# A change to a kernel

A Trainium2 kernel in Tile. Each change is traced through the code before it is run; then its result is given, and at the end why.

## The inputs

From the reference program:

~~~python
D_MODEL = 1024
BATCH = 1
SEQ = 1024
DEPTH = 2
N_A_LAYERS = DEPTH // 2
N_B_LAYERS = DEPTH - N_A_LAYERS
D_FF = 4 * D_MODEL
A_HEADS = 4
A_QK_DIM = D_MODEL // (2 * A_HEADS)
A_V_DIM = D_MODEL // A_HEADS
A_CHUNK = 64
A_Q_COLS = A_HEADS * A_QK_DIM
A_V_COLS = A_HEADS * A_V_DIM
A_IN_COLS = 2 * A_Q_COLS + 2 * A_V_COLS + 2 * A_HEADS
B_HEADS = 8
B_HEAD_DIM = D_MODEL // (2 * B_HEADS)
B_V_DIM = 2 * B_HEAD_DIM
B_Q_COLS = B_HEADS * 2 * B_HEAD_DIM
B_K_COLS = B_HEADS * 2 * B_HEAD_DIM
B_KV_COLS = B_K_COLS + B_HEADS * B_V_DIM
Q_BLOCK = 128
ROPE_THETA = 500000.0
ROPE_DIM = B_HEAD_DIM // 4
NORM_EPS = 1e-6
SUBLN_EPS = 1e-5
kernel_name = "yoco_mlstm_diffattn_hybrid"
~~~

The reference program's inputs, by name, type and shape:

~~~text
x: float32 [1, 1024, 1024]
c: float32 [1, 1024]
positions: int32 [1, 1024]
ada_w: float32 [2, 1024, 6144]
ada_b: float32 [2, 6144]
norm_mix_g: float32 [2, 1024]
norm_mlp_g: float32 [2, 1024]
mlp_w_up: float32 [2, 1024, 4096]
mlp_w_down: float32 [2, 4096, 1024]
mlstm_w_in: float32 [1, 1024, 3080]
mlstm_b_gates: float32 [1, 2, 4]
mlstm_head_g: float32 [1, 1024]
mlstm_w_out: float32 [1, 1024, 1024]
kv_norm_g: float32 [1024]
kv_ada_w: float32 [1024, 2048]
kv_ada_b: float32 [2048]
kv_w: float32 [1024, 2048]
diff_w_q: float32 [1, 1024, 1024]
diff_lambda: float32 [1, 4, 64]
diff_subln_g: float32 [1, 128]
diff_w_out: float32 [1, 1024, 1024]
final_norm_g: float32 [1024]
~~~

## The kernel

This version passes the check below. Parts that the changes do not touch are left out, as marked.

~~~python
import math
from contextlib import ExitStack
import concourse.bass as bass
import concourse.tile as tile
from concourse import mybir
from concourse._compat import with_exitstack
F32 = mybir.dt.float32
F32R = mybir.dt.float32r
I32 = mybir.dt.int32
AF = mybir.ActivationFunctionType
ALU = mybir.AluOpType
AX = mybir.AxisListType
PSUM = bass.MemoryType.PSUM
DRAM = bass.MemoryType.DRAM
P = 128
T = 1024
D = 1024
NB = D // P
HT = 512
AH, DK, DV = 4, 128, 256
VW = DV + 2
NC = T // P
BH, BD, BV = 8, 64, 128
FFG = (6, 6, 5, 5, 5, 5)
AHEAD = 1
WPRI = 300
LN_EXP = "natural_log_exp_and_others"
NG = 2 * AH
EPS = 1e-6
SUB_EPS = 1e-5
LAM_INIT = 0.8 - 0.6 * math.exp(-0.3 * (2 - 1))
BIG = 1e30
V_ADAB, V_KVB, V_NMIX, V_NMLP, V_KVN, V_FIN, V_HEAD, V_SUB, V_FREQ = 0, 96, 112, 128, 144, 152, 160, 168, 169
NVEC = 170
C_ID, C_TRI, C_LO, C_HI, C_LAST, C_ONE, C_CAUS, C_NEG = range(8)
@with_exitstack
def tile_yoco(ctx: ExitStack, tc: tile.TileContext, x, c, pos, cst, vec, bg, lp, ada,
              w_in, w_v0, w_v, w_o, w_mo, w_kv, w_vb, w_q, w_do, w_up, w_dn, out, stop=None):
    nc = tc.nc
    pe, act, dve, sp = nc.tensor, nc.scalar, nc.vector, nc.sync
    cp = ctx.enter_context(tc.tile_pool(name="cp", bufs=1))
    rawp = ctx.enter_context(tc.tile_pool(name="rawp", bufs=3))
    wp = ctx.enter_context(tc.tile_pool(name="wp", bufs=3))
    dr = ctx.enter_context(tc.tile_pool(name="dr", bufs=1, space=DRAM))
    pools = {}
    def gps():
        return pools["g"].tile([P, HT], F32, tag="g", name="gps")
    def nps():
        return pools["n"].tile([P, HT], F32, tag="n", name="nps")
    def ctile(shape, name, dt=F32):
        return cp.tile(shape, dt, tag=name, name=name)
    def f32(ap):
        return ap.bitcast(F32)
    silp = ExitStack()
    sil = silp.enter_context(tc.tile_pool(name="silp", bufs=1, side="right")).tile([P, D], F32, tag="sil", name="sil")
    sp.dma_start(out=sil, in_=c.partition_broadcast(P))
    vc = ctile([P, NVEC], "vc")
    sp.dma_start(out=vc, in_=vec)
    cs = ctile([P, 8, P], "cs")
    ident, one = cs[:, C_ID], cs[:, C_ONE]
    identr = ctile([P, P], "identr", F32R)
    negr = ctile([P, P], "negr", F32R)
    epsc = ctile([P, 1], "epsc")
    dve.memset(epsc, EPS)
    yh = ctile([P, 2, NB, HT], "yh", F32R)
    yl = ctile([P, 2, NB, HT], "yl", F32R)
    acc = [ctile([P, HT], f"acc{h}") for h in range(2)]
    mod = ctile([P, 112], "mod")
    acol = ctile([P, 5, NB], "acol")
    tdr = dr.tile([2, 8, T], F32, tag="tdr", name="tdr")
    xdr = dr.tile([P, 2, NB, HT], F32, tag="xdr", name="xdr")
    kdr = dr.tile([2, 2 * BH, BD, T], F32, tag="kdr", name="kdr")
    qdr = dr.tile([2 * BH, 2, BD, T], F32, tag="qdr", name="qdr")
    odr = dr.tile([2, 6, P, HT], F32, tag="odr", name="odr")
    vdr = dr.tile([BH, P, NC, BV], F32, tag="vdr", name="vdr")
    def silu(dst, src, tmp):
        act.activation(tmp, src, AF.Sigmoid)
        dve.tensor_tensor(out=dst, in0=src, in1=tmp, op=ALU.mult)
    stmp = rawp.tile([P, D], F32, tag="raw", name="stmp")
    silu(sil, sil, stmp)
    with ExitStack() as ph:
        rp = ph.enter_context(tc.tile_pool(name="rp", bufs=1))
        w = T // 16
        pi = rp.tile([P, w], I32, tag="pi", name="pi")
        sp.dma_start(out=pi, in_=pos.rearrange("(c t) -> c t", t=w).partition_broadcast(8))
        ang = rp.tile([P, w], F32, tag="ang", name="ang")
        cos = rp.tile([P, w], F32, tag="cos", name="cos")
        sin = rp.tile([P, w], F32, tag="sin", name="sin")
        dve.tensor_copy(out=ang, in_=pi)
        dve.tensor_scalar(out=ang, in0=ang, scalar1=vc[:, V_FREQ:V_FREQ + 1], scalar2=None, op0=ALU.mult)
        MAGIC = 12582912.0
# ... lines 92 to 109 left out
    def ada_bias(n):
        dve.tensor_tensor(out=mod[:, n - 7:n + 1], in0=mod[:, n - 7:n + 1],
                          in1=vc[:, V_ADAB + n - 7:V_ADAB + n + 1], op=ALU.add)
    def ada_tile(n):
        r = rawp.tile([P, D], F32, tag="raw", name="adar")
        sp.dma_start(out=r, in_=ada[n])
        dve.tensor_tensor_reduce(r, r, sil, 1.0, 0.0, ALU.mult, ALU.add, mod[:, n:n + 1])
    pend = [n for n in range(16, 48)] + [n for n in range(96, 112)] + [n for n in range(48, 96)]
    def bgwork(k=1):
        for _ in range(k):
            if pend:
                n = pend.pop(0)
                ada_tile(n)
                if n % 8 == 7:
                    ada_bias(n)
    def mcol(l, which, nb):
        return mod[:, l * 48 + which * 8 + nb:l * 48 + which * 8 + nb + 1]
    def scale_cols(slot, sc0, g0):
        dve.scalar_tensor_tensor(acol[:, slot, :], mod[:, sc0:sc0 + 8], 1.0, vc[:, g0:g0 + 8], ALU.add, ALU.mult)
    def split(ph, pl, src):
        act.copy(out=ph, in_=src)
        dve.tensor_tensor(out=pl, in0=src, in1=f32(ph), op=ALU.subtract)
    def wload(src, shape, nbg=1):
        with tc.high_priority(offset=WPRI):
            r = rawp.tile(shape, F32, tag="raw", name="wraw")
            sp.dma_start(out=r, in_=src)
            h = wp.tile(shape, F32R, tag="wh", name="wh")
            l = wp.tile(shape, F32R, tag="wl", name="wl")
            split(h, l, r)
        bgwork(nbg)
        return h, l
    def mm3(ps, wh, wl, a, b, first, last):
        pe.matmul(ps, lhsT=wh, rhs=a, start=first, stop=False)
        pe.matmul(ps, lhsT=wh, rhs=b, start=False, stop=False)
        pe.matmul(ps, lhsT=wl, rhs=a, start=False, stop=last)
    def gemm(srcs, nk, ah, al, consume, nbg=1, halves=(0, 1), first=2, merged=False, hooks=None, pre=None,
             after=None, joint=False):
        sizes = [first]
        while sum(sizes) < len(srcs):
            sizes.append(min(2, len(srcs) - sum(sizes)))
        groups = [list(range(sum(sizes[:i]), sum(sizes[:i + 1]))) for i in range(len(sizes))]
        def load(g):
            return [wload(srcs[i], [P, nk, P], nbg(i) if callable(nbg) else nbg) for i in g]
        nxt = pre or load(groups[0])
        for gi, g in enumerate(groups):
            ws, n = nxt, len(g)
            if hooks and gi in hooks:
                hooks[gi]()
            if merged and gi == 0:
                passes = [[(h, i) for h in halves for i in range(n)]]
            else:
                passes = [[(halves[0], i) for i in range(n)]]
                if len(halves) == 1 and gi:
                    passes = [[(halves[0], i)] for i in range(n)]
                elif len(halves) == 2:
                    if gi == 0:
                        passes += [[(halves[1], i) for i in range(min(2, n))]] + [[(halves[1], i)] for i in range(2, n)]
                    else:
                        passes += [[(halves[1], i)] for i in range(n)]
            held = {}
            for pi, cells in enumerate(passes):
                for c in cells:
                    held[c] = gps()
                for k in range(nk):
                    for h, i in cells:
                        mm3(held[h, i], ws[i][0][:, k], ws[i][1][:, k], ah(h, k), al(h, k), k == 0, k == nk - 1)
                    if k == 0 and pi == 0 and gi + 1 < len(groups):
                        nxt = load(groups[gi + 1])
                for h in halves:
                    if joint and gi == 0 and (h, 0) in held and (h, 1) not in held:
                        continue
                    idx = sorted(i for hh, i in held if hh == h)
                    if idx:
                        consume(g[idx[0]], h, [held.pop((h, i)) for i in idx])
                        if after and idx[-1] == n - 1 and (gi, h) in after:
                            after[gi, h]()
    def yhk(half, k):
        return yh[:, half, k]
    def ylk(half, k):
        return yl[:, half, k]
    def token_steps(src, w, consume, nbg=1, hook=None):
        ws = [wload(src[j], [P, 4, w], nbg) for j in range(2)]
        for tb in range(NC):
            ps = gps()[:, :w]
            half, o = tb // 4, (tb % 4) * P
            for k in range(NB):
                wh, wl = ws[k // 4]
                a, b = yh[:, half, k, o:o + P], yl[:, half, k, o:o + P]
                pe.matmul(ps, lhsT=a, rhs=wh[:, k % 4], start=k == 0, stop=False)
                pe.matmul(ps, lhsT=a, rhs=wl[:, k % 4], start=False, stop=False)
                pe.matmul(ps, lhsT=b, rhs=wh[:, k % 4], start=False, stop=k == NB - 1)
                if k % 2:
                    yield
            consume(tb, ps)
            if tb == 3 and hook:
                hook()
    def token_major(*args, **kw):
        for _ in token_steps(*args, **kw):
            pass
    def sumsq(np_, src, half, first):
        if first:
            act.activation(acc[half], src, AF.Square)
        else:
            s = np_.tile([P, HT], F32, tag="s", name="sq")
            act.activation(s, src, AF.Square)
            dve.tensor_tensor(out=acc[half], in0=acc[half], in1=s, op=ALU.add)
    def rstd_of(np_, half, ps=None):
# ... lines 217 to 219 left out
        v = np_.tile([P, HT], F32, tag="s", name="nv")
        q = np_.tile([P, HT], F32, tag="s", name="nq")
        r = np_.tile([P, HT], F32, tag=f"rb{half}", name="rb", bufs=1)
        act.activation(r, ps, AF.Ln, bias=epsc, scale=1.0 / D)
# ... lines 224 to 229 left out
    def modulate1(np_, xt, rb, half, k, a, b, on_act=False):
        z = np_.tile([P, HT], F32, tag="s", name="z")
        dve.tensor_tensor(out=z, in0=xt[:, half, k], in1=rb, op=ALU.mult)
        act.activation(yh[:, half, k], z, AF.Identity, bias=b, scale=a)
        if on_act:
            act.activation(z, z, AF.Identity, bias=b, scale=a)
        else:
            dve.tensor_scalar(out=z, in0=z, scalar1=a, scalar2=b, op0=ALU.mult, op1=ALU.add)
        dve.tensor_tensor(out=yl[:, half, k], in0=z, in1=f32(yh[:, half, k]), op=ALU.subtract)
    def modulate(np_, xt, rb, half, slot, shift):
        for k in range(NB):
            modulate1(np_, xt, rb, half, k, acol[:, slot, k:k + 1], shift(k), k % 2 == 1)
    def rstd_small(lp2, d1, n):
        r = lp2.tile([P, n], F32, tag="r", name="r")
        w2 = lp2.tile([P, n], F32, tag="w2", name="w2")
        act.activation(r, d1, AF.Ln)
        act.activation(r, r, AF.Exp, scale=-0.5)
        dve.tensor_tensor(out=w2, in0=r, in1=r, op=ALU.mult)
        dve.scalar_tensor_tensor(w2, w2, -0.5, d1, ALU.mult, ALU.mult)
        dve.scalar_tensor_tensor(r, w2, 1.5, r, ALU.add, ALU.mult)
        return r
    def load_x(xt, src):
        for half in range(2):
            for k in range(0, NB, 4):
                sp.dma_start(out=xt[:, half, k:k + 4], in_=src[:, half, k:k + 4])
    def finish(xt):
        for half in range(2):
            sp.dma_start(out=out[:, half], in_=xt[:, half])
    start = ExitStack()
    xp = start.enter_context(tc.tile_pool(name="xp", bufs=1, side="right"))
    np_ = start.enter_context(tc.tile_pool(name="np0", bufs=4, side="right"))
    pools["g"] = start.enter_context(tc.tile_pool(name="pg0", bufs=4, space=PSUM))
    pools["n"] = start.enter_context(tc.tile_pool(name="pn0", bufs=2, space=PSUM))
    xt = xp.tile([P, 2, NB, HT], F32, tag="x", name="x")
    with ExitStack() as ph:
        ap0 = ph.enter_context(tc.tile_pool(name="ap0", bufs=8))
        def ada_pair(k):
            for n in (k, 8 + k):
                r = ap0.tile([P, D], F32, tag="r", name="adar")
                sp.dma_start(out=r, in_=ada[n])
                dve.tensor_tensor_reduce(r, r, sil, 1.0, 0.0, ALU.mult, ALU.add, mod[:, n:n + 1])
            dve.tensor_tensor(out=mod[:, k:k + 9:8], in0=mod[:, k:k + 9:8],
                              in1=vc[:, V_ADAB + k:V_ADAB + k + 9:8], op=ALU.add)
            dve.scalar_tensor_tensor(acol[:, 0, k:k + 1], mod[:, 8 + k:9 + k], 1.0, vc[:, V_NMIX + k:V_NMIX + k + 1],
                                     ALU.add, ALU.mult)
        def norm0(half):
            ps = nps()
            for k in range(NB):
                q = np_.tile([P, HT], F32, tag="s", name="sq")
                act.activation(q, xt[:, half, k], AF.Square)
                pe.matmul(ps, lhsT=one, rhs=q, start=k == 0, stop=k == NB - 1)
            return rstd_of(np_, half, ps)
        for k in range(3):
            ada_pair(k)
        for k in range(0, NB, 4):
            sp.dma_start(out=xt[:, 0, k:k + 4], in_=x[:, 0, k:k + 4])
        sp.dma_start(out=cs, in_=cst)
        pre = [wload(w_in[n], [P, NB, P], 0) for n in range(2)]
        for k in range(0, NB, 4):
            sp.dma_start(out=xt[:, 1, k:k + 4], in_=x[:, 1, k:k + 4])
        act.copy(out=identr, in_=ident)
        act.copy(out=negr, in_=cs[:, C_NEG])
# ... lines 292 to 298 left out
    mp = mps.enter_context(tc.tile_pool(name="mp", bufs=1))
    qT = mp.tile([P, AH, T], F32, tag="qT", name="qT")
    kT = mp.tile([P, AH, T], F32, tag="kT", name="kT")
    gt = mp.tile([P, NC, NG], F32, tag="gt", name="gt")
    bgt = mp.tile([P, NG], F32, tag="bgt", name="bgt")
    sp.dma_start(out=bgt, in_=bg.partition_broadcast(P))
    with start:
        def qk_out(g, half, pss):
            for i, ps in enumerate(pss):
                nb = g + i
                if nb < AH:
                    act.copy(out=qT[:, nb, half * HT:half * HT + HT], in_=ps)
                else:
                    act.mul(out=kT[:, nb - AH, half * HT:half * HT + HT], in_=ps, mul=float(DK ** -0.5))
# ... lines 313 to 315 left out
    vp = vps.enter_context(tc.tile_pool(name="vp", bufs=1, side="right"))
    va = vp.tile([P, NC, AH, VW], F32, tag="va", name="va")
    dve.memset(va[:, :, :, DV:], 1.0)
    def transposed(half, psum):
        for vb in range(NB):
            ps = psum(vb)
            h, v0 = vb // 2, (vb % 2) * P
            for q in range(4):
                pe.transpose(ps[:, q * P:(q + 1) * P], va[:, half * 4 + q, h, v0:v0 + P], ident)
            g = vc[:, V_HEAD + vb:V_HEAD + vb + 1]
            act.mul(out=yh[:, half, vb], in_=ps, mul=g)
            dve.scalar_tensor_tensor(yl[:, half, vb], ps, g, f32(yh[:, half, vb]), ALU.mult, ALU.subtract)
    with ExitStack() as ph:
        pools["g"] = ph.enter_context(tc.tile_pool(name="pg1", bufs=3, space=PSUM))
        pm = ph.enter_context(tc.tile_pool(name="pm", bufs=1, space=PSUM))
        def v_out(h):
            off = NG if h == 0 else 0
            def f(tb, ps):
                act.copy(out=va[:, tb, h, 0:DV], in_=ps[:, off:])
                if h == 0:
                    dve.tensor_tensor(out=gt[:, tb], in0=ps[:, 0:NG], in1=bgt, op=ALU.add)
            return f
        token_major(w_v0, DV + NG, v_out(0))
        def small(name):
            return mp.tile([P, NC, AH], F32, tag=name, name=name)
# ... lines 341 to 353 left out
        m, fp, nb0, fe, ml, u, mm, b0, me, wsx, wold, em = [
            small(n) for n in ("m", "fp", "nb0", "fe", "ml", "u", "mm", "b0", "me", "wsx", "wold", "em")]
        def flat(t):
            return t.rearrange("p c h -> p (c h)")
        with ExitStack() as ph1:
            trp = ph1.enter_context(tc.tile_pool(name="tr", bufs=1))
            rows = trp.tile([AH, 3, T], F32, tag="rows", name="rows")
            for j, src in enumerate((ic, lf)):
                for half in range(2):
                    ps = pm.tile([P, HT], F32, tag="mb", name="rps")
# ... lines 364 to 367 left out
            ps = pm.tile([P, HT], F32, tag="mb", name="mps")
# ... lines 369 to 371 left out
        lp2 = ph.enter_context(tc.tile_pool(name="lp2", bufs=2))
        ps = pm.tile([P, HT], F32, tag="mb", name="mps")
        for j, (sel, src) in enumerate(((C_TRI, lf), (C_LO, lf), (C_HI, lf), (C_LAST, m))):
            pe.matmul(ps[:, j * 32:j * 32 + 32], lhsT=cs[:, sel], rhs=flat(src), start=True, stop=True)
        for j, dst in enumerate((fp, nb0, fe, ml)):
            dve.tensor_copy(out=flat(dst), in_=ps[:, j * 32:j * 32 + 32])
        dve.tensor_tensor(out=mm, in0=m, in1=fp, op=ALU.subtract)
# ... lines 379 to 387 left out
        def recurrence(h):
            C = None
            for half in range(2):
# ... lines 391 to 393 left out
                mb = pm.tile([P, 4, P], F32, tag="mb", name="mb")
                for q in range(4):
                    pe.transpose(mb[:, q], mm[:, half * 4 + q, h:h + 1].to_broadcast([P, P]), ident)
                wi = lp2.tile([P, 4, P], F32, tag="wi", name="wi")
                dve.tensor_tensor(out=wi, in0=mb, in1=cs[:, C_CAUS:C_CAUS + 1].to_broadcast([P, 4, P]), op=ALU.add)
                qs = lp2.tile([P, 4, P], F32, tag="qs", name="qs")
# ... lines 400 to 406 left out
                sps = pm.tile([P, 4, P], F32, tag="s", name="sps")
# ... lines 408 to 410 left out
                kps = pm.tile([P, 4, P], F32, tag="k", name="kps")
                for q in range(4):
                    pe.transpose(kps[:, q], kT[:, h, tsl[q]], ident)
                kw = lp2.tile([P, 4, P], F32, tag="kw", name="kw")
                dve.tensor_tensor(out=kw, in0=kps, in1=wsx[:, chs, h].unsqueeze(2).to_broadcast([P, 4, P]), op=ALU.mult)
                ss = lp2.tile([P, 4], F32, tag="ss", name="ss")
                for q in range(4):
                    ch = half * 4 + q
                    ps = pm.tile([P, HT], F32, tag="h", name="hps")[:, :VW]
# ... lines 420 to 422 left out
                    if ch < NC - 1:
                        Cn = lp2.tile([P, VW], F32, tag="C", name="C")
                        st = pm.tile([P, HT], F32, tag="st", name="stps")[:, :VW]
# ... lines 426 to 430 left out
                        C = Cn
                    act.copy(out=va[:, ch, h], in_=ps)
                    jk = lp2.tile([P, DV], F32, tag="jk", name="jk", bufs=1)
                    act.activation(jk, va[:, ch, h, 0:DV], AF.Square, accum_out=ss[:, q:q + 1])
                den = va[:, chs, h, DV]
                d1 = lp2.tile([P, 4], F32, tag="d1", name="d1")
# ... lines 437 to 445 left out
        def o_out(h):
            def f(tb, ps):
                s = lp2.tile([P, DV], F32, tag="os", name="os")
                sig[0] = act.activation(s, ps, AF.Sigmoid)
                dve.tensor_tensor(out=va[:, tb, h, 0:DV], in0=va[:, tb, h, 0:DV], in1=s, op=ALU.mult)
            return f
# ... lines 452 to 456 left out
        for h in range(AH):
            token_major(w_o[h], DV, o_out(h),
                        hook=(lambda: transposed(0, lambda vb: pm.tile([P, HT], F32, tag="mb" if vb % 2 else "s", name="tps")))
# ... lines 460 to 463 left out
    def residual(np_, xt, gcol, norm):
        def f(g, half, pss):
            for i, ps in enumerate(pss):
                nb = g + i
                dve.scalar_tensor_tensor(xt[:, half, nb], ps, gcol(nb), xt[:, half, nb], ALU.mult, ALU.add)
                if norm:
                    sumsq(np_, xt[:, half, nb], half, nb == 0)
        return f
    def mlp_norm(np_, l, xt, slot, half=0):
        def f():
            rb = rstd_of(np_, half)
            modulate(np_, xt, rb, half, slot, lambda k: mcol(l, 3, k))
        return f
    def mlp(np_, l, xt, slot, nbg, hook, before=None):
        mlp_norm(np_, l, xt, slot, 1)()
        with ExitStack() as ph:
            hp = ph.enter_context(tc.tile_pool(name=f"hp{l}", bufs=1))
            hh = hp.tile([P, 2, max(FFG), HT], F32R, tag="hh", name="hh")
            hl = hp.tile([P, 2, max(FFG), HT], F32R, tag="hl", name="hl")
            f0, d0 = 0, 0
            for gi, n in enumerate(FFG):
                def up_out(g, half, pss):
                    for i, ps in enumerate(pss):
                        j = g + i
                        r = np_.tile([P, HT], F32, tag="s", name="r")
                        act.activation(r, ps, AF.Relu)
                        act.activation(hh[:, half, j], r, AF.Square)
                        dve.tensor_tensor(out=r, in0=r, in1=r, op=ALU.mult)
                        dve.tensor_tensor(out=hl[:, half, j], in0=r, in1=f32(hh[:, half, j]), op=ALU.subtract)
# ... lines 493 to 506 left out
    def resident(ph, name):
        xp = ph.enter_context(tc.tile_pool(name="xp" + name, bufs=1))
        np_ = ph.enter_context(tc.tile_pool(name="np" + name, bufs=4))
        pools["g"] = ph.enter_context(tc.tile_pool(name="pg" + name, bufs=4, space=PSUM))
        pools["n"] = ph.enter_context(tc.tile_pool(name="pn" + name, bufs=3, space=PSUM))
        return xp.tile([P, 2, NB, HT], F32, tag="x", name="x"), np_
    l0 = ExitStack()
    xt, np_ = resident(l0, "1")
    def project0(half, hooks):
        gemm([w_mo[n] for n in range(8)], NB, yhk, ylk, residual(np_, xt, lambda nb: mcol(0, 2, nb), True), 0, (half,),
             hooks=hooks)
# ... lines 518 to 530 left out
    def q_norm(half):
        def f():
            kvn[half] = rstd_of(np_, half)
            modulate(np_, xt, kvn[half], half, 3, lambda k: mcol(1, 0, k))
            sp.dma_start(out=xdr[:, half], in_=xt[:, half])
        return f
# ... lines 537 to 546 left out
    scr = rps.enter_context(tc.tile_pool(name="scr", bufs=2, side="right"))
    cos = scr.tile([P, T], F32, tag="cos", name="cos", bufs=1)
    sin = scr.tile([P, T], F32, tag="sin", name="sin", bufs=1)
    for j, t in enumerate((cos, sin)):
        sp.dma_start(out=t, in_=tdr[j].partition_broadcast(16))
    def rope_out(dst, scale):
        def f(g, half, pss):
            tsl = slice(half * HT, half * HT + HT)
            def store(nb, src, sc):
                h = scr.tile([P, HT], F32R, tag="sh", name="sh")
                l = scr.tile([P, HT], F32R, tag="sl", name="sl")
                if sc != 1.0:
                    act.mul(out=h, in_=src, mul=sc)
                    dve.scalar_tensor_tensor(l, src, sc, f32(h), ALU.mult, ALU.subtract)
                else:
                    split(h, l, src)
                for s, t in ((0, h), (1, l)):
                    sp.dma_start(out=dst(s)[:, nb * 8:nb * 8 + 8, tsl], in_=f32(t))
            if g == 0:
                a, b = pss[:2]
                r1 = scr.tile([P, HT], F32, tag="r1", name="r1", bufs=1)
                r2 = scr.tile([P, HT], F32, tag="r2", name="r2", bufs=1)
                t = scr.tile([P, HT], F32, tag="t", name="t", bufs=1)
# ... lines 570 to 583 left out
    def v_store(cc, scr):
        def f(tb, ps):
            v = scr.tile([P, 2, BV], F32, tag="sv", name="sv")
            act.copy(out=v, in_=ps.rearrange("p (h v) -> p h v", h=2))
            for j in range(2):
                sp.dma_start(out=vdr[2 * cc + j, :, tb], in_=v[:, j])
        return f
# ... lines 591 to 593 left out
    def kv_norm(half):
        return lambda: modulate(np_, xt, kvn[half], half, 2, lambda k: mod[:, 96 + k:97 + k])
# ... lines 596 to 602 left out
    gsub = ctile([P, 1], "gsub")
    with ExitStack() as ph:
        lamp = ph.enter_context(tc.tile_pool(name="lamp", bufs=1))
        lpt = lamp.tile([P, 4, BD], F32, tag="lpt", name="lpt")
        sp.dma_start(out=lpt, in_=lp.partition_broadcast(P))
        lam = lamp.tile([P, 2], F32, tag="lam", name="lam")
# ... lines 609 to 615 left out
    with ExitStack() as ph:
        kp = ph.enter_context(tc.tile_pool(name="kp", bufs=2))
        ap_ = ph.enter_context(tc.tile_pool(name="ap", bufs=2))
        psc = ph.enter_context(tc.tile_pool(name="psc", bufs=2, space=PSUM))
        pt = ph.enter_context(tc.tile_pool(name="pt", bufs=3, space=PSUM))
        pools["g"] = ph.enter_context(tc.tile_pool(name="pf", bufs=1, space=PSUM))
        heads, units = {}, {}
        def load(h):
            ka, kb, qs = [], [], []
            for f in range(2):
                g = 2 * h + f
                a = kp.tile([P, T], F32R, tag=f"ka{f}", name="ka")
                b = kp.tile([P, T], F32R, tag=f"kb{f}", name="kb")
                q = kp.tile([P, T], F32R, tag=f"q{f}", name="q")
                sp.dma_start(out=f32(q), in_=qdr[g].rearrange("s d t -> (s d) t"))
                for s, t in ((0, a), (1, b)):
                    for dup in range(2):
                        sp.dma_start(out=f32(t[dup * BD:dup * BD + BD]), in_=kdr[s, g])
                ka.append(a)
                kb.append(b)
                qs.append(q)
            heads[h] = dict(ka=ka, kb=kb, qs=qs)
        def load_v(h):
            v = heads[h]["v"] = kp.tile([P, NC, BV], F32, tag="v", name="v")
            sp.dma_start(out=v, in_=vdr[h])
        def scores(h, qb):
            H = heads[h]
            n = qb + 1
            if qb % 4 == 0:
                H["ls"] = ap_.tile([P, 2, 4], F32, tag="ls", name="ls", bufs=4)
            ls, pp = H["ls"], []
            both = psc.tile([P, 2, HT], F32, tag="sc", name="sc") if n <= 4 else None
            mx = ap_.tile([P, 2], F32, tag="mx", name="mx", bufs=4)
            for f in range(2):
                ps = both[:, f] if n <= 4 else psc.tile([P, T], F32, tag="sc", name="sc")
                lq = H["qs"][f][:, qb * P:qb * P + P]
                for k0 in range(0, n * P, HT):
                    k1 = min(n * P, k0 + HT)
                    last = k1 == n * P
                    pe.matmul(ps[:, k0:k1], lhsT=lq, rhs=H["ka"][f][:, k0:k1], start=True, stop=False)
                    pe.matmul(ps[:, k0:k1], lhsT=lq, rhs=H["kb"][f][:, k0:k1], start=False, stop=not last)
                pe.matmul(ps[:, n * P - P:n * P], lhsT=identr, rhs=negr, start=False, stop=True)
                if n > 4:
                    dve.tensor_reduce(out=mx[:, f:f + 1], in_=ps[:, 0:n * P], axis=AX.X, op=ALU.max, negate=True)
                elif f == 1:
                    dve.tensor_reduce(out=mx, in_=both[:, :, 0:n * P], axis=AX.X, op=ALU.max, negate=True)
                pp.append(ps)
            pf = [ap_.tile([P, T], F32, tag=f"p{f}", name="pf", bufs=AHEAD + 1) for f in range(2)]
            for f in range(2):
                act.activation(pf[f][:, 0:n * P], pp[f][:, 0:n * P], AF.Exp, bias=mx[:, f:f + 1],
                               accum_out=ls[:, f, qb % 4:qb % 4 + 1])
            units[h, qb] = pf, ls
        def combine(h, qb):
            H = heads[h]
            n, j = qb + 1, qb % 4
            (p0, p1), ls = units.pop((h, qb))
            cc = ap_.tile([P, 1], F32, tag="cc", name="cc", bufs=4)
            dve.reciprocal(cc, ls[:, 1, j:j + 1])
            dve.scalar_tensor_tensor(cc, ls[:, 0, j:j + 1], nlam, cc, ALU.mult, ALU.mult)
            dve.scalar_tensor_tensor(p0[:, 0:n * P], p1[:, 0:n * P], cc, p0[:, 0:n * P], ALU.mult, ALU.add)
            at = ap_.tile([P, NC, P], F32, tag="at", name="at")
            for k0 in range(0, n, 4):
                k1 = min(n, k0 + 4)
                ps = pt.tile([P, 4, P], F32, tag="tp", name="tps")
                for k in range(k0, k1):
                    pe.transpose(ps[:, k - k0], p0[:, k * P:k * P + P], ident)
                act.copy(out=at[:, k0:k1], in_=ps[:, 0:k1 - k0])
            units[h, qb] = at, ls
        def values(h, qb):
            H = heads[h]
            n, j = qb + 1, qb % 4
            at, ls = units.pop((h, qb))
            if j == 0:
                H["o"] = ap_.tile([P, 4, BV], F32, tag="o32", name="o32")
                H["ss"] = ap_.tile([P, 4], F32, tag="ss", name="ss", bufs=3)
            ps = pt.tile([P, HT], F32, tag="tp", name="ops")[:, 0:BV]
            for k in range(n):
                pe.matmul(ps, lhsT=at[:, k], rhs=H["v"][:, k], start=k == 0, stop=k == n - 1)
            act.copy(out=H["o"][:, j], in_=ps)
            sq = ap_.tile([P, BV], F32, tag="sq", name="sq")
            act.activation(sq, H["o"][:, j], AF.Square, accum_out=H["ss"][:, j:j + 1])
            return H["o"], H["ss"], ls
        def subnorm(h, half, o32, ss, ls):
            v = ap_.tile([P, 4], F32, tag="v", name="v")
            dve.scalar_tensor_tensor(v, ls[:, 0], SUB_EPS, ls[:, 0], ALU.mult, ALU.mult)
            dve.scalar_tensor_tensor(v, ss, 1.0 / BV, v, ALU.mult, ALU.add)
            r = rstd_small(ap_, v, 4)
            dve.tensor_tensor(out=o32, in0=o32, in1=r.unsqueeze(2).to_broadcast([P, 4, BV]), op=ALU.mult)
            ps = pt.tile([P, HT], F32, tag="tp", name="rps")
            for qb in range(4):
                pe.transpose(ps[:, qb * P:qb * P + P], o32[:, qb], ident)
            if h < 6:
                ot = ap_.tile([P, HT], F32, tag="ot", name="ot")
                act.mul(out=ot, in_=ps, mul=gsub)
                sp.dma_start(out=odr[half, h], in_=ot)
            else:
                act.mul(out=yh[:, half, h], in_=ps, mul=gsub)
                dve.scalar_tensor_tensor(yl[:, half, h], ps, gsub, f32(yh[:, half, h]), ALU.mult, ALU.subtract)
        def reload(half, h):
            ot = ap_.tile([P, HT], F32, tag="ot", name="ot")
            sp.dma_start(out=ot, in_=odr[half, h])
            split(yh[:, half, h], yl[:, half, h], ot)
        def chunks():
            for cc in range(1, 4):
                yield from token_steps(w_vb[cc], 256, v_store(cc, ap_))
        seq = [(h, qb) for h in range(BH) for qb in range(NC)]
        load(0)
        load_v(0)
        for i in range(AHEAD):
            scores(*seq[i])
        norms = []
        filler, done = chunks(), 0
        back = [(half, h) for half in range(2) for h in range(6)]
        for i in range(len(seq) + 2):
            if i < 45:
                goal = 32 * (i + 1) // 13 if i < 13 else 32 + 2 * (i - 12)
                while done < min(goal, 96):
                    next(filler, None)
                    done += 1
            elif i == 45:
                for _ in filler:
                    pass
            if i % 8 == 6 and i < 56:
                load_v(i // 8 + 1)
            if i >= 50 and back:
                reload(*back.pop(0))
            if i < len(seq):
                h, qb = seq[i]
                if qb == 1 and h + 1 < BH:
                    load(h + 1)
                if i + AHEAD < len(seq):
                    scores(*seq[i + AHEAD])
                combine(h, qb)
            while norms:
                subnorm(*norms.pop(0))
            if 0 < i <= len(seq):
                h, qb = seq[i - 1]
                r = values(h, qb)
                if qb % 4 == 3:
                    norms.append((h, qb // 4) + r)
    with ExitStack() as ph:
        xt, np_ = resident(ph, "2")
        load_x(xt, xdr)
        scale_cols(4, 48 + 32, V_NMLP + 8)
        def project1(half, hooks):
            gemm([w_do[n] for n in range(8)], NB, yhk, ylk, residual(np_, xt, lambda nb: mcol(1, 2, nb), True), 0,
                 (half,), hooks=hooks)
        project1(0, None)
# ... lines 764 to 767 left out
        def final(half):
            rb = rstd_of(np_, half)
            for k in range(NB):
                dve.scalar_tensor_tensor(xt[:, half, k], xt[:, half, k], vc[:, V_FIN + k:V_FIN + k + 1], rb,
                                         ALU.mult, ALU.mult)
                sp.dma_start(out=out[:, half, k], in_=xt[:, half, k])
# ... lines 774 to 780 left out
    def cont(v):
        return np.ascontiguousarray(v)
    def station(w):
        n = w.shape[1] // P
        return cont(w.reshape(NB, P, n, P).transpose(2, 1, 0, 3))
    def moving(w, cols):
        n = w.shape[1] // cols
        return cont(w.reshape(2, 4, P, n, cols).transpose(3, 0, 2, 1, 4))
    def col(v):
        return v.reshape(-1, P).T
# ... lines 791 to 795 left out
    cst = np.zeros((P, 8, P), f)
# ... lines 797 to 821 left out
    def rotated(w):
        return w.reshape(D, 2 * BH, 8, 8).transpose(0, 2, 1, 3).reshape(D, D)
# ... lines 824 to 839 left out
_INS = ["x", "c", "pos", "cst", "vec", "bg", "lp", "ada", "w_in", "w_v0", "w_v", "w_o", "w_mo", "w_kv", "w_vb",
        "w_q", "w_do", "w_up", "w_dn"]
_OUT = (P, 2, NB, HT)
def kernel(**inputs):
# ... lines 844 to 849 left out
    for name in _INS:
        v = np.ascontiguousarray(laid[name])
        arrays[f"in_{name}_dram"] = v
        args.append(nc.dram_tensor(f"in_{name}_dram", v.shape, mybir.dt.from_np(v.dtype), kind="ExternalInput").ap())
    args.append(nc.dram_tensor("out_0_dram", _OUT, F32, kind="ExternalOutput").ap())
# ... lines 855 to 860 left out
~~~

## The check

Each version is built for the chip and then run in the instruction-level simulator with its race detector on. The run must end, and the outputs must be finite and agree with the reference within bounds. A version can fail by a data race, a semaphore race, a deadlock, NaN or inf, wrong values, a read of memory that it has not written, or a refusal by the build. The simulator fills memory that was never written with NaN and refuses most reads of bytes that still belong to an earlier tile. Tile gives a tile its slot at its first write; tiles of one tag take their slots in the order in which the code first writes them, while other ready work may be reordered; a deadlock over slots is found when the kernel is built. The race detector takes semaphore waits and drains, with what follows from them, as order. Queue order serves between TensorE's matmuls and transposes, except in the row-tile case below; on another engine it does not order a compute instruction's write after an earlier compute instruction's read, whatever the distance. It also counts as data races, when nothing orders them, two engines on one PSUM bank and 32-partition quadrant, reads included; two matmuls from different row tiles of one tiling mode into one bank and quadrant; and two Pool instructions in which different Q7 cores both read or both write the same 16 partitions, the cores being counted from each operand's start partition. A wait on an engine's compute instruction covers its earlier compute instructions. Most reads of SBUF or PSUM bytes last written under another tensor's name are refused, padding included.

## Change 1, to the kernel above

~~~diff
--- before.py
+++ after.py
@@ -1,5 +1,5 @@
 import math
-from contextlib import ExitStack
+from contextlib import ExitStack, nullcontext
 import concourse.bass as bass
 import concourse.tile as tile
 from concourse import mybir
@@ -22,7 +22,12 @@
 NC = T // P
 BH, BD, BV = 8, 64, 128
 FFG = (6, 6, 5, 5, 5, 5)
-AHEAD = 1
+AHEAD = 2
+LAG = 1
+OTB = 2
+STEPS = "scnv"
+FULL, PSTEP = 5, 2
+ORDER = {(0, 8): (0, 1, 2, 3, 4, 5, 6, 7), (0, 4): (0, 1, 2, 3), (4, 8): (4, 5, 6, 7)}
 WPRI = 300
 LN_EXP = "natural_log_exp_and_others"
 NG = 2 * AH
@@ -32,7 +37,8 @@
 BIG = 1e30
 V_ADAB, V_KVB, V_NMIX, V_NMLP, V_KVN, V_FIN, V_HEAD, V_SUB, V_FREQ = 0, 96, 112, 128, 144, 152, 160, 168, 169
 NVEC = 170
-C_ID, C_TRI, C_LO, C_HI, C_LAST, C_ONE, C_CAUS, C_NEG = range(8)
+C_ID, C_ONE, C_NEG, C_TRI, C_LO, C_HI, C_LAST, C_CAUS = range(8)
+CK = 3
 @with_exitstack
 def tile_yoco(ctx: ExitStack, tc: tile.TileContext, x, c, pos, cst, vec, bg, lp, ada,
               w_in, w_v0, w_v, w_o, w_mo, w_kv, w_vb, w_q, w_do, w_up, w_dn, out, stop=None):
@@ -56,7 +62,7 @@
     sp.dma_start(out=sil, in_=c.partition_broadcast(P))
     vc = ctile([P, NVEC], "vc")
     sp.dma_start(out=vc, in_=vec)
-    cs = ctile([P, 8, P], "cs")
+    cs = ctile([P, CK, P], "cs")
     ident, one = cs[:, C_ID], cs[:, C_ONE]
     identr = ctile([P, P], "identr", F32R)
     negr = ctile([P, P], "negr", F32R)
@@ -71,7 +77,7 @@
     xdr = dr.tile([P, 2, NB, HT], F32, tag="xdr", name="xdr")
     kdr = dr.tile([2, 2 * BH, BD, T], F32, tag="kdr", name="kdr")
     qdr = dr.tile([2 * BH, 2, BD, T], F32, tag="qdr", name="qdr")
-    odr = dr.tile([2, 6, P, HT], F32, tag="odr", name="odr")
+    odr = dr.tile([2, BH, 2, P, HT], F32, tag="odr", name="odr")
     vdr = dr.tile([BH, P, NC, BV], F32, tag="vdr", name="vdr")
     def silu(dst, src, tmp):
         act.activation(tmp, src, AF.Sigmoid)
@@ -187,7 +193,7 @@
         return yh[:, half, k]
     def ylk(half, k):
         return yl[:, half, k]
-    def token_steps(src, w, consume, nbg=1, hook=None):
+    def token_steps(src, w, consume, nbg=1, hook=None, gate=nullcontext):
         ws = [wload(src[j], [P, 4, w], nbg) for j in range(2)]
         for tb in range(NC):
             ps = gps()[:, :w]
@@ -195,12 +201,12 @@
             for k in range(NB):
                 wh, wl = ws[k // 4]
                 a, b = yh[:, half, k, o:o + P], yl[:, half, k, o:o + P]
-                pe.matmul(ps, lhsT=a, rhs=wh[:, k % 4], start=k == 0, stop=False)
-                pe.matmul(ps, lhsT=a, rhs=wl[:, k % 4], start=False, stop=False)
-                pe.matmul(ps, lhsT=b, rhs=wh[:, k % 4], start=False, stop=k == NB - 1)
-                if k % 2:
-                    yield
+                with gate():
+                    pe.matmul(ps, lhsT=a, rhs=wh[:, k % 4], start=k == 0, stop=False)
+                    pe.matmul(ps, lhsT=a, rhs=wl[:, k % 4], start=False, stop=False)
+                    pe.matmul(ps, lhsT=b, rhs=wh[:, k % 4], start=False, stop=k == NB - 1)
             consume(tb, ps)
+            yield
             if tb == 3 and hook:
                 hook()
     def token_major(*args, **kw):
@@ -283,7 +289,7 @@
             ada_pair(k)
         for k in range(0, NB, 4):
             sp.dma_start(out=xt[:, 0, k:k + 4], in_=x[:, 0, k:k + 4])
-        sp.dma_start(out=cs, in_=cst)
+        sp.dma_start(out=cs, in_=cst[:, 0:CK])
         pre = [wload(w_in[n], [P, NB, P], 0) for n in range(2)]
         for k in range(0, NB, 4):
             sp.dma_start(out=xt[:, 1, k:k + 4], in_=x[:, 1, k:k + 4])
@@ -302,6 +308,8 @@
     gt = mp.tile([P, NC, NG], F32, tag="gt", name="gt")
     bgt = mp.tile([P, NG], F32, tag="bgt", name="bgt")
     sp.dma_start(out=bgt, in_=bg.partition_broadcast(P))
+    cm = mp.tile([P, 8 - CK, P], F32, tag="cm", name="cm")
+    sp.dma_start(out=cm, in_=cst[:, CK:])
     with start:
         def qk_out(g, half, pss):
             for i, ps in enumerate(pss):
@@ -372,7 +380,7 @@
         lp2 = ph.enter_context(tc.tile_pool(name="lp2", bufs=2))
         ps = pm.tile([P, HT], F32, tag="mb", name="mps")
         for j, (sel, src) in enumerate(((C_TRI, lf), (C_LO, lf), (C_HI, lf), (C_LAST, m))):
-            pe.matmul(ps[:, j * 32:j * 32 + 32], lhsT=cs[:, sel], rhs=flat(src), start=True, stop=True)
+            pe.matmul(ps[:, j * 32:j * 32 + 32], lhsT=cm[:, sel - CK], rhs=flat(src), start=True, stop=True)
         for j, dst in enumerate((fp, nb0, fe, ml)):
             dve.tensor_copy(out=flat(dst), in_=ps[:, j * 32:j * 32 + 32])
         dve.tensor_tensor(out=mm, in0=m, in1=fp, op=ALU.subtract)
@@ -395,7 +403,7 @@
                 for q in range(4):
                     pe.transpose(mb[:, q], mm[:, half * 4 + q, h:h + 1].to_broadcast([P, P]), ident)
                 wi = lp2.tile([P, 4, P], F32, tag="wi", name="wi")
-                dve.tensor_tensor(out=wi, in0=mb, in1=cs[:, C_CAUS:C_CAUS + 1].to_broadcast([P, 4, P]), op=ALU.add)
+                dve.tensor_tensor(out=wi, in0=mb, in1=cm[:, C_CAUS - CK:C_CAUS - CK + 1].to_broadcast([P, 4, P]), op=ALU.add)
                 qs = lp2.tile([P, 4, P], F32, tag="qs", name="qs")
                 for q in range(4):
                     ch = half * 4 + q
@@ -617,33 +625,34 @@
         kp = ph.enter_context(tc.tile_pool(name="kp", bufs=2))
         ap_ = ph.enter_context(tc.tile_pool(name="ap", bufs=2))
         psc = ph.enter_context(tc.tile_pool(name="psc", bufs=2, space=PSUM))
-        pt = ph.enter_context(tc.tile_pool(name="pt", bufs=3, space=PSUM))
-        pools["g"] = ph.enter_context(tc.tile_pool(name="pf", bufs=1, space=PSUM))
-        heads, units = {}, {}
-        def load(h):
+        pt = ph.enter_context(tc.tile_pool(name="pt", bufs=2, space=PSUM))
+        pools["g"] = ph.enter_context(tc.tile_pool(name="pf", bufs=2, space=PSUM))
+        heads, units, lead = {}, {}, [None]
+        def load(h, b0, b1):
             ka, kb, qs = [], [], []
+            qt, kt = slice(b0 * P, b1 * P), slice(0, b1 * P)
             for f in range(2):
                 g = 2 * h + f
                 a = kp.tile([P, T], F32R, tag=f"ka{f}", name="ka")
                 b = kp.tile([P, T], F32R, tag=f"kb{f}", name="kb")
                 q = kp.tile([P, T], F32R, tag=f"q{f}", name="q")
-                sp.dma_start(out=f32(q), in_=qdr[g].rearrange("s d t -> (s d) t"))
+                sp.dma_start(out=f32(q[:, qt]), in_=qdr[g, :, :, qt].rearrange("s d t -> (s d) t"))
                 for s, t in ((0, a), (1, b)):
                     for dup in range(2):
-                        sp.dma_start(out=f32(t[dup * BD:dup * BD + BD]), in_=kdr[s, g])
+                        sp.dma_start(out=f32(t[dup * BD:dup * BD + BD, kt]), in_=kdr[s, g, :, kt])
                 ka.append(a)
                 kb.append(b)
                 qs.append(q)
             heads[h] = dict(ka=ka, kb=kb, qs=qs)
-        def load_v(h):
-            v = heads[h]["v"] = kp.tile([P, NC, BV], F32, tag="v", name="v")
-            sp.dma_start(out=v, in_=vdr[h])
+        def load_v(h, b0, b1):
+            heads[h]["v"] = kp.tile([P, NC, BV], F32, tag="v", name="v")
+            sp.dma_start(out=heads[h]["v"][:, 0:b1], in_=vdr[h, :, 0:b1])
         def scores(h, qb):
             H = heads[h]
             n = qb + 1
-            if qb % 4 == 0:
-                H["ls"] = ap_.tile([P, 2, 4], F32, tag="ls", name="ls", bufs=4)
-            ls, pp = H["ls"], []
+            if ("ls", qb // 4) not in H:
+                H["ls", qb // 4] = ap_.tile([P, 2, 4], F32, tag="ls", name="ls", bufs=6)
+            ls, pp = H["ls", qb // 4], []
             both = psc.tile([P, 2, HT], F32, tag="sc", name="sc") if n <= 4 else None
             mx = ap_.tile([P, 2], F32, tag="mx", name="mx", bufs=4)
             for f in range(2):
@@ -652,7 +661,7 @@
                 for k0 in range(0, n * P, HT):
                     k1 = min(n * P, k0 + HT)
                     last = k1 == n * P
-                    pe.matmul(ps[:, k0:k1], lhsT=lq, rhs=H["ka"][f][:, k0:k1], start=True, stop=False)
+                    lead[0] = pe.matmul(ps[:, k0:k1], lhsT=lq, rhs=H["ka"][f][:, k0:k1], start=True, stop=False)
                     pe.matmul(ps[:, k0:k1], lhsT=lq, rhs=H["kb"][f][:, k0:k1], start=False, stop=not last)
                 pe.matmul(ps[:, n * P - P:n * P], lhsT=identr, rhs=negr, start=False, stop=True)
                 if n > 4:
@@ -660,7 +669,7 @@
                 elif f == 1:
                     dve.tensor_reduce(out=mx, in_=both[:, :, 0:n * P], axis=AX.X, op=ALU.max, negate=True)
                 pp.append(ps)
-            pf = [ap_.tile([P, T], F32, tag=f"p{f}", name="pf", bufs=AHEAD + 1) for f in range(2)]
+            pf = [ap_.tile([P, T], F32, tag=f"p{f}", name="pf", bufs=AHEAD + 1 - f * (AHEAD - 1)) for f in range(2)]
             for f in range(2):
                 act.activation(pf[f][:, 0:n * P], pp[f][:, 0:n * P], AF.Exp, bias=mx[:, f:f + 1],
                                accum_out=ls[:, f, qb % 4:qb % 4 + 1])
@@ -685,17 +694,19 @@
             H = heads[h]
             n, j = qb + 1, qb % 4
             at, ls = units.pop((h, qb))
-            if j == 0:
-                H["o"] = ap_.tile([P, 4, BV], F32, tag="o32", name="o32")
-                H["ss"] = ap_.tile([P, 4], F32, tag="ss", name="ss", bufs=3)
-            ps = pt.tile([P, HT], F32, tag="tp", name="ops")[:, 0:BV]
+            if ("o", qb // 4) not in H:
+                H["o", qb // 4] = ap_.tile([P, 4, BV], F32, tag="o32", name="o32", bufs=3), ap_.tile(
+                    [P, 4], F32, tag="ss", name="ss", bufs=4), []
+            o32, ss, seen = H["o", qb // 4]
+            ps = gps()[:, 0:BV]
             for k in range(n):
                 pe.matmul(ps, lhsT=at[:, k], rhs=H["v"][:, k], start=k == 0, stop=k == n - 1)
-            act.copy(out=H["o"][:, j], in_=ps)
+            act.copy(out=o32[:, j], in_=ps)
             sq = ap_.tile([P, BV], F32, tag="sq", name="sq")
-            act.activation(sq, H["o"][:, j], AF.Square, accum_out=H["ss"][:, j:j + 1])
-            return H["o"], H["ss"], ls
-        def subnorm(h, half, o32, ss, ls):
+            act.activation(sq, o32[:, j], AF.Square, accum_out=ss[:, j:j + 1])
+            seen.append(qb)
+            return (o32, ss, ls) if len(seen) == 4 else None
+        def subnorm(direct, h, half, o32, ss, ls):
             v = ap_.tile([P, 4], F32, tag="v", name="v")
             dve.scalar_tensor_tensor(v, ls[:, 0], SUB_EPS, ls[:, 0], ALU.mult, ALU.mult)
             dve.scalar_tensor_tensor(v, ss, 1.0 / BV, v, ALU.mult, ALU.add)
@@ -704,55 +715,108 @@
             ps = pt.tile([P, HT], F32, tag="tp", name="rps")
             for qb in range(4):
                 pe.transpose(ps[:, qb * P:qb * P + P], o32[:, qb], ident)
-            if h < 6:
-                ot = ap_.tile([P, HT], F32, tag="ot", name="ot")
-                act.mul(out=ot, in_=ps, mul=gsub)
-                sp.dma_start(out=odr[half, h], in_=ot)
-            else:
+            if direct:
                 act.mul(out=yh[:, half, h], in_=ps, mul=gsub)
                 dve.scalar_tensor_tensor(yl[:, half, h], ps, gsub, f32(yh[:, half, h]), ALU.mult, ALU.subtract)
+                return
+            oh = ap_.tile([P, HT], F32R, tag="ot", name="oh", bufs=OTB)
+            ol = ap_.tile([P, HT], F32R, tag="ot", name="ol", bufs=OTB)
+            act.mul(out=oh, in_=ps, mul=gsub)
+            dve.scalar_tensor_tensor(ol, ps, gsub, f32(oh), ALU.mult, ALU.subtract)
+            for j, t in enumerate((oh, ol)):
+                sp.dma_start(out=odr[half, h, j], in_=f32(t))
         def reload(half, h):
-            ot = ap_.tile([P, HT], F32, tag="ot", name="ot")
-            sp.dma_start(out=ot, in_=odr[half, h])
-            split(yh[:, half, h], yl[:, half, h], ot)
+            for j, t in enumerate((yh, yl)):
+                sp.dma_start(out=f32(t[:, half, h]), in_=odr[half, h, j])
         def chunks():
             for cc in range(1, 4):
                 yield from token_steps(w_vb[cc], 256, v_store(cc, ap_))
-        seq = [(h, qb) for h in range(BH) for qb in range(NC)]
-        load(0)
-        load_v(0)
+        def project_a():
+            nxt = wload(w_do[0], [P, NB, P], 0)
+            for nb in range(NB):
+                wh, wl = nxt
+                xs = ap_.tile([P, HT], F32, tag="ot", name="xs", bufs=OTB)
+                sp.dma_start(out=xs, in_=xdr[:, 0, nb])
+                ps = gps()
+                for k in range(NB):
+                    mm3(ps, wh[:, k], wl[:, k], yhk(0, k), ylk(0, k), k == 0, k == NB - 1)
+                    if k == 0 and nb + 1 < NB:
+                        nxt = wload(w_do[nb + 1], [P, NB, P], 0)
+                dve.scalar_tensor_tensor(xs, ps, mcol(1, 2, nb), xs, ALU.mult, ALU.add)
+                sp.dma_start(out=xdr[:, 0, nb], in_=xs)
+                if nb == 0:
+                    act.activation(acc[0], xs, AF.Square)
+                else:
+                    s = ap_.tile([P, HT], F32, tag="ot", name="xq", bufs=OTB)
+                    act.activation(s, xs, AF.Square)
+                    dve.tensor_tensor(out=acc[0], in0=acc[0], in1=s, op=ALU.add)
+                yield
+        jobs = [(h, 0, NC) for h in range(FULL)]
+        jobs += [(h, q0, q0 + 4) for q0 in (0, 4) for h in range(FULL, BH)]
+        seq = [(h, qb) for h, q0, q1 in jobs for qb in ORDER[q0, q1]]
+        load_at, v_at, due, n = {}, {}, [(0, 0)], 0
+        for j, (h, q0, q1) in enumerate(jobs[1:]):
+            ln = jobs[j][2] - jobs[j][1]
+            load_at[n + 1] = (h, q0, q1)
+            v_at[n + ln - 2] = (h, q0, q1)
+            if h >= 2 and due[-1][1] < (h // 2 - 1) * NC + q1:
+                due.append((n + ln - 2, (h // 2 - 1) * NC + q1))
+            n += ln
+        def goal(i):
+            for (i0, g0), (i1, g1) in zip(due, due[1:]):
+                if i0 <= i <= i1:
+                    return g0 + (g1 - g0) * (i - i0) // (i1 - i0)
+            return due[-1][1]
+        load(*jobs[0])
+        load_v(*jobs[0])
         for i in range(AHEAD):
             scores(*seq[i])
-        norms = []
-        filler, done = chunks(), 0
-        back = [(half, h) for half in range(2) for h in range(6)]
-        for i in range(len(seq) + 2):
-            if i < 45:
-                goal = 32 * (i + 1) // 13 if i < 13 else 32 + 2 * (i - 12)
-                while done < min(goal, 96):
-                    next(filler, None)
-                    done += 1
-            elif i == 45:
-                for _ in filler:
-                    pass
-            if i % 8 == 6 and i < 56:
-                load_v(i // 8 + 1)
-            if i >= 50 and back:
-                reload(*back.pop(0))
-            if i < len(seq):
-                h, qb = seq[i]
-                if qb == 1 and h + 1 < BH:
-                    load(h + 1)
+        norms, back, begun = [], ([], []), []
+        fill, proj, done = chunks(), project_a(), 0
+        ready = (20, 24)
+        for i in range(len(seq) + 2 + LAG):
+            while done < goal(i):
+                next(fill, None)
+                done += 1
+                if done == ready[1]:
+                    for _ in fill:
+                        pass
+            if i in v_at:
+                load_v(*v_at[i])
+            for half in range(2):
+                if back[half] and done >= ready[half]:
+                    reload(*back[half].pop(0))
+            if i in load_at:
+                load(*load_at[i])
+            def do_scores():
                 if i + AHEAD < len(seq):
                     scores(*seq[i + AHEAD])
-                combine(h, qb)
-            while norms:
-                subnorm(*norms.pop(0))
-            if 0 < i <= len(seq):
-                h, qb = seq[i - 1]
-                r = values(h, qb)
-                if qb % 4 == 3:
-                    norms.append((h, qb // 4) + r)
+            def do_combine():
+                if i < len(seq):
+                    combine(*seq[i])
+            def do_norms():
+                while norms and norms[0][0] < i - LAG:
+                    nrm = norms.pop(0)[1:]
+                    direct = done >= ready[nrm[1]]
+                    subnorm(direct, *nrm)
+                    if not direct:
+                        back[nrm[1]].append((nrm[1], nrm[0]))
+                    if nrm[0] == BH - 1 and nrm[1] == 0:
+                        begun.append(i)
+            def do_values():
+                if 0 < i <= len(seq):
+                    h, qb = seq[i - 1]
+                    r = values(h, qb)
+                    if r:
+                        norms.append((i, h, qb // 4) + r)
+            for step in STEPS:
+                dict(s=do_scores, c=do_combine, n=do_norms, v=do_values)[step]()
+            if begun and i > begun[0] and not back[0] and (i - begun[0]) % PSTEP == 0:
+                next(proj, None)
+        while back[1]:
+            reload(*back[1].pop(0))
+        for _ in proj:
+            pass
     with ExitStack() as ph:
         xt, np_ = resident(ph, "2")
         load_x(xt, xdr)
@@ -760,7 +824,6 @@
         def project1(half, hooks):
             gemm([w_do[n] for n in range(8)], NB, yhk, ylk, residual(np_, xt, lambda nb: mcol(1, 2, nb), True), 0,
                  (half,), hooks=hooks)
-        project1(0, None)
         project1(1, {1: mlp_norm(np_, 1, xt, 4)} if stop != 3 else None)
         if stop == 3:
             finish(xt)
~~~

### Trace

1. The hunks in order.
   - Import of `nullcontext`; `AHEAD = 2`, `LAG`, `OTB`, `STEPS`, `FULL`, `PSTEP`, `ORDER`.
   - Constants renumbered, `CK = 3`; `cs` shrinks to 3 blocks, and the other 5 go to `cm` in pool `mp`.
   - `odr` becomes `[2, BH, 2, P, HT]`.
   - `token_steps` gets `gate` and yields once per `tb`.
   - PSUM pool `pt` drops 3 to 2, and `pf` rises 1 to 2.
   - `load` and `load_v` take block ranges.
   - Buffer counts: `ls` 6, `p0` 3, `p1` 2, `o32` 3, `ss` 4.
   - `values` uses `gps()`; `subnorm` writes `yh`/`yl` directly or goes through `odr`; `reload` is plain DMA.
   - `project_a` replaces `project1(0, None)`; the main loop gets a new schedule.

2. Constants. `ident`, `one` and negr's source are indices 0, 1, 2, all inside `cs`, loaded from `cst[:, 0:CK]`. `cm[:, sel - CK]` uses 0 to 3, and the causal block is 7-3 = 4 of 5. `cm` is filled by `sp.dma_start(out=cm, in_=cst[:, CK:])` before its first read. The host fill of `cst` is left out; the host needs the same names, and this is not guessed at.

3. `token_steps`. Each `next` now runs one `gps()` tile from first matmul through `consume`, so no `g` tile stays open over a yield. `nullcontext()` is a valid context. Chunks 1 to 3 give 8 yields each, 24 in all. Hidden callers of the generator, if any, are not judged.

4. The job table. `jobs` is heads 0-4 whole (40 units), then (5,0,4), (6,0,4), (7,0,4), (5,4,8), (6,4,8), (7,4,8): 64 units. By hand:
   - `load_at`: 1, 9, 17, 25, 33, 41, 45, 49, 53, 57.
   - `v_at`: 6, 14, 22, 30, 38, 42, 46, 50, 54, 58.
   - `due`: (0,0), (14,8), (30,16), (42,20), (54,24).

5. Is `vdr` written before `load_v` reads it? At i=14 `goal` is 8, so chunk 1 is finished, and head 2 is loaded after the `while`. At 30, done is 16 and head 4 is covered. At 42, done is 20: head 6 needs blocks 0-3 of chunk 3, and those are steps 17-20. At 46 head 7 needs the same four. At 54, done is 24, before head 6 loads all eight. Each read follows its writer in the code, on one DRAM tile that Tile tracks.

6. Do scores start before their load? Job (5,4,8) starts at unit 52 and is scored at i=50; its load is at 49. The (6,0,4) job starts at 44, is scored at 42 and loaded at 41. Replacing `heads[5]` at 49 is harmless: its old values ended at i=44, and `norms` carries the tiles. Partial loads: for (5,0,4) `q` and `ka` columns 0:512 are written and `n <= 4` reads no more. For (5,4,8) `q` columns 512:1024 are read and written, with `ka` 0:1024. `v[:, 0:b1]` covers `range(n)`. The slice in `qdr[g, :, :, qt]` keeps s-stride 64 times d-stride, so `(s d)` still merges.

7. `kp` slots, two per tag. The load at n+1 reuses the job before the running one, last scored at n-3. `load_v` at n+ln-2 (n+2 or later) reuses a `v` last read at i=n. Both old readers precede the new write.

8. Could `p1`, with 2 slots and `AHEAD = 2`, deadlock? At step i `scores(i+2)` is written before `combine(i)`. Its second exp needs the slot of `p1[i]`, freed by the read in combine(i):
   `dve.scalar_tensor_tensor(p0[:, 0:n * P], p1[:, 0:n * P], cc, ...)`
   That read needs `p0`, `p1`, `ls` and `cc` of unit i, none behind the waiting exp. The remaining combine work needs a `tp` slot and an `at` slot; `at[i-2]` was read by values in step i-1. The scheduler can place this ready work first, and the slot comes free. `p0` has three slots and never waits that way. The held exp keeps one `sc` slot, which only scores(i+3) wants. There is no cycle.

9. Remaining tags. `ot` has two slots: `oh`+`ol` are two, and `xs`+`xq` are two, each pair written before the next pair and released by work that needs no later `ot` tile. `o32` peaks at two live, and `ls` at about three of six. PSUM: `sc` 2x2 banks, `tp` 2, `g` 2, together 8 of 8.

10. SBUF grows near a limit, so the attention phase is added up (bytes per partition, 32-byte padding).
   - Visible `cp`: vc 704, cs 1536, identr+negr 1024, yh+yl 65536, acc 4096, mod 448, acol 160, epsc+gsub 64 = 73568.
   - `rawp` 3x4224 and `wp` 6x4224 = 38016.
   - `kp` 12x4096 + 2x4096 = 57344.
   - `ap`: p0 12288, p1 8192, at 8192, o32 6144, ot 4096, sv 2048, sq 1024, small ones about 770 = about 42750.
   - Sum: about 211680. The Trainium skill puts usable space at about 208 KiB, 212992 bytes. About 1.3 KiB remains, enough for a small hidden tile such as the one behind `nlam`.
   - A `sil` still open (4096) would not fit. Its close is left out, so that stays unseen. With `cs` at eight blocks the sum would be 214240, so the split brings it under the limit.

11. Are `yh`/`yl` overwritten while the filler still reads them? Half 0 is last read at step 20 and half 1 at step 24; `ready = (20, 24)` matches, and at 24 the generator is drained. Heads 0-4 half 0 go to `odr` (head 4 at i=38, done 18) and are reloaded at i=42-46. Heads 5, 6, 7 go direct at 46, 50, 54. Half 1: heads 0-4 are reloaded at 54-58, and heads 5, 6, 7 are direct at 58, 62, 66. The last index is 66, and 64 < 66-1 holds, so the final norm is emitted.

12. `project_a`. `begun` is 54, so steps run at 56, 58, ... 66 (six), and the closing `for` runs the other two. By 56 all eight half-0 heads are written and `back[0]` is empty. `mcol(1, 2, nb)` is `mod` 64-71: between the last filler `wload`, which precedes i=56, and the old `project1(0)`, no printed line writes `mod`, so the values are the ones used before. `xs` is read from `xdr[:, 0, nb]`, updated, and written back to the same block; `load_x(xt, xdr)` comes after in the code, and Tile tracks the DRAM tile. `acc[0]` starts with the square at `nb == 0` and adds seven more, which `mlp_norm(np_, 1, xt, 4)` then uses.

13. Operands. The Trainium skill allows one PSUM tensor input to a VectorE instruction; `ol`'s takes `ps` from PSUM and `f32(oh)` from SBUF. `xs` with `ps` is the same form. All `odr` DMAs join SBUF and DRAM through F32 views, so nothing is cast. `oh` is already rounded to F32R, so `reload` restores the high and low parts `split` would give.

14. Weighing. No fault was found on the printed lines. Residual risks are the narrow SBUF total and unseen host and caller lines. The riskiest new access is `project_a` reading `yh[:, 0]` during attention, closed by `if begun and i > begun[0] and not back[0]`. The forecast is a pass.

Verdict before the run: it passes the check (chance of passing: 85 in 100).

### Result

The version passed the check.

## Why change 1 passed

A near version deadlocked:

~~~text
DeadlockException: Deadlock detected!
Tile ol_13580 (needed by I-13582, InstTensorScalarPtr from kernel.py::725) is waiting for a slot of tag 'ot' of pool 'ap' (bufs=2); all of that tag's slots are held by oh_13579, xs_13486.
Tile gps_13900 (needed by I-13901, InstMatmult from kernel.py::703) is waiting for a slot of tag 'g' of pool 'pf' (bufs=2); all of that tag's slots are held by gps_13675, gps_13809.
Tile wh_14241 (needed by I-14243, InstTensorCopy from kernel.py::135) is waiting for a slot of tag 'wh' (without tag= or offset=, a tile's tag is its name) of pool 'wp' (bufs=3); all of that tag's slots are held by wh_13815, wh_13984, wh_14114.
[cut]
~~~

From that version to this one (the hunks that bear on the fault; 3 others are left out):

~~~diff
--- before.py
+++ after.py
@@ -24,7 +24,8 @@
 FFG = (6, 6, 5, 5, 5, 5)
 AHEAD = 2
+LAG = 1
 OTB = 2
 STEPS = "scnv"
-FULL, PSTEP = 4, 4
+FULL, PSTEP = 5, 2
 ORDER = {(0, 8): (0, 1, 2, 3, 4, 5, 6, 7), (0, 4): (0, 1, 2, 3), (4, 8): (4, 5, 6, 7)}
 WPRI = 300
@@ -743,5 +743,4 @@
                     if k == 0 and nb + 1 < NB:
                         nxt = wload(w_do[nb + 1], [P, NB, P], 0)
-                    yield
                 dve.scalar_tensor_tensor(xs, ps, mcol(1, 2, nb), xs, ALU.mult, ALU.add)
                 sp.dma_start(out=xdr[:, 0, nb], in_=xs)
@@ -752,4 +751,5 @@
                     act.activation(s, xs, AF.Square)
                     dve.tensor_tensor(out=acc[0], in0=acc[0], in1=s, op=ALU.add)
+                yield
         jobs = [(h, 0, NC) for h in range(FULL)]
         jobs += [(h, q0, q0 + 4) for q0 in (0, 4) for h in range(FULL, BH)]
@@ -760,6 +760,6 @@
             load_at[n + 1] = (h, q0, q1)
             v_at[n + ln - 2] = (h, q0, q1)
-            if h >= 2 and due[-1][1] < (h // 2 - 1) * 32 + q1 * 4:
-                due.append((n + ln - 2, (h // 2 - 1) * 32 + q1 * 4))
+            if h >= 2 and due[-1][1] < (h // 2 - 1) * NC + q1:
+                due.append((n + ln - 2, (h // 2 - 1) * NC + q1))
             n += ln
         def goal(i):
@@ -774,6 +774,6 @@
         norms, back, begun = [], ([], []), []
         fill, proj, done = chunks(), project_a(), 0
-        ready = (80, 96)
-        for i in range(len(seq) + 2):
+        ready = (20, 24)
+        for i in range(len(seq) + 2 + LAG):
             while done < goal(i):
                 next(fill, None)
~~~

The easiest place to break is tag `ot`, two slots shared by `xs`, `xq`, `oh` and `ol`. From block 1 on, the last read of `xs` is `act.activation(s, xs, AF.Square)`, which first writes `xq`, so with two slots the pair `oh`, `ol` must not come between `xs` and `xq` in the tag's order. Tile gives slots at first writes, in code order (a stated checker rule).

In the near version `project_a` yielded after every `k`. If its loop, whose stepping lines are not printed, took `PSTEP` project steps per `i`, then `FULL, PSTEP = 4, 4` gives project steps from i = 50 and block 1's `xs` open at i = 53. There `done` is 95, short of 96, so the subnorm of head 4's second half takes `oh` and `ol`. `ol` waits for the slot of `xs`; `xs` waits for `xq`; `xq` comes behind `ol`. The message names the first of these waits: `ol_13580` waiting, slots held by `oh_13579, xs_13486`. The `g` and `wh` waits are likely consequences. That block 1 is the one named is likely.

The passing version yields once, after the `xq` work, so one trip opens and closes both tiles. Moreover `done` is 24 by i = 54, before the first `project_a` step at 56, so later subnorms are direct and take no `ot` tile.

On a chip. No chip run of this version is shown, and a pass in the simulator leaves that open.

The trace in hindsight. The forecast was right. Step 9 decided it: `xs` and `xq` are two tiles for two slots, "each pair written before the next pair", which is what the near version broke. Step 12 shows the project steps starting at 56, and step 11 that subnorms are direct by then, though neither joins this to tag `ot`. The SBUF sum of 211680 recounts correctly. The pass settles for this build the doubts that rested on left-out lines: `sil` in step 10 and the host fill of `cst` in step 2. Hidden callers in step 3 caused no failure.

To carry over. When a generator interleaves with other work that shares a tile tag, check at each `yield` which tiles are still open, and whether releasing one needs a later tile of the same tag.
